# A change to a kernel

A Trainium2 kernel in raw Bass. Each change is traced through the code before it is run; then its result is given, and at the end why.

## The inputs

From the reference program:

~~~python
D_MODEL = 1024
BATCH = 1
SEQ = 512
DEPTH = 1
HEAD_DIM = 64
NA_HEADS = 8
NA_WIDTH = NA_HEADS * HEAD_DIM
NA_ROWS = 8
NA_COLS = 16
GRID_W = 64
DIL_PAIRS = ((128, 1), (512, 4), (2048, 16))
NB_GROUPS = len(DIL_PAIRS)
NB_HEADS_PER_GROUP = 4
NB_HEADS = NB_GROUPS * NB_HEADS_PER_GROUP
NB_WIDTH = NB_HEADS * HEAD_DIM
ALIBI_MAX_EXP = 8.0
LOCAL_QBLOCK = 64
D_FF = 2816
N_IN = 3 * NA_WIDTH + 3 * NB_WIDTH + 2 * D_MODEL
NORM_EPS = 1e-6
ATTN_SCALE = HEAD_DIM ** -0.5
DEPTH_2 = 2
CHUNK = 64
Q_BLOCK = 128
N_MIXERS = 4
GW = D_MODEL // N_MIXERS
HG = GW // HEAD_DIM
CG = GW // HG
DQ = HEAD_DIM // 2
RW_DECAY_RANK = 32
RW_A_RANK = 32
RW_GATE_RANK = 64
RW_GN_EPS = 64e-5
SG_CHUNK = 128
FFN_CONV = 3
ROPE_THETA = 10000.0
EPS = 1e-6
NEG_INF = -1e30
A_SIZES = [GW, GW, GW, RW_DECAY_RANK, RW_A_RANK, RW_GATE_RANK]
B_SIZES = [GW, GW, GW]
C_SIZES = [GW, GW]
D_SIZES = [GW, GW, GW, HG]
GROUP_COLS = [sum(A_SIZES), sum(B_SIZES), sum(C_SIZES), sum(D_SIZES)]
def setup_inputs(seed=0):
    out = dict(first_inputs(seed))
    for name, value in second_inputs(seed + 1).items():
        if name != "x":
            out[name + "_2"] = value
    return out
def setup_inputs(seed=0):
    import zlib
    import numpy as np
    out = dict(_drawn_inputs(seed))
    spreads = {}
    factors = {'ffn2_post_g': 3.532,
     'ada_b_2': 2.67,
     'norm1_g_2': 4.674,
     'norm2_g_2': 4.237,
     'rw_w0_2': 4.168,
     'rw_w_up_2': 4.879,
     'rw_a0_2': 8.0,
     'rw_k_k_2': 200.0,
     'rw_k_a_2': 8.0,
     'rw_ln_g_2': 64.0,
     'rw_ln_b_2': 200.0,
     'df_lam_q1_2': 43.882,
     'df_lam_k1_2': 42.815,
     'df_lam_q2_2': 8.0,
     'df_lam_k2_2': 64.0,
     'df_q_g_2': 8.0,
     'df_k_g_2': 8.0,
     'df_sub_g_2': 200.0,
     'sg_b_2': 23.163,
     'sg_ln_g_2': 35.69,
     'sg_ln_b_2': 64.0,
     'fx_q_g_2': 67.842,
     'fx_k_g_2': 65.933,
     'fx_f_b_2': 34.454,
     'ffn_conv_b_2': 22.806}
    for name, (base, spread) in spreads.items():
        noise = np.random.default_rng([zlib.crc32(name.encode()), seed]).standard_normal(out[name].shape)
        drawn = base * np.exp(spread * noise) if base else spread * noise
        out[name] = jnp.asarray(drawn.astype(out[name].dtype))
    for name, factor in factors.items():
        out[name] = (out[name] * factor).astype(out[name].dtype)
    return out
~~~

## The kernel

This version passes the check below. Parts that the changes do not touch are left out, as marked.

~~~python
from contextlib import ExitStack, contextmanager
import numpy as np
import concourse.bass as bass
from concourse import mybir
F32 = mybir.dt.float32
F32R = mybir.dt.float32r
ALU = mybir.AluOpType
ACT = mybir.ActivationFunctionType
AX = mybir.AxisListType
P = 128
T = 512
NT = T // P
D = 1024
KD = D // P
FF = 2816
KF = FF // P
HD = 64
EPS = 1e-6
NEG = -1e30
RAW = 4
HI = 4
LO = 2
PRIME = 64
AHEAD = 2
BT = 896
class Counts:
    def __init__(self, known):
        self.known, self.names, self.value = known, {}, {}
        self.scope, self.stream, self.now = "", "", 0
    def bind(self, sems):
        self.sems = sems
    def of(self, stream, i, name):
        return f"{stream}.{i}/{name}"
    def turn(self, stream, i):
        self.stream, self.now = stream, i
    @contextmanager
    def layer(self, l):
        self.scope = f"L{l}."
        yield l
        self.scope = ""
    def mark(self, sem, name):
        self.value[sem] = self.value.get(sem, PRIME) + 1
        self.names[self.scope + name] = (sem, self.value[sem])
        if self.stream:
            self.names[self.scope + self.of(self.stream, self.now, name)] = (sem, self.value[sem])
        return self.sems[sem], 1
    def done(self, name, back=0):
        if not self.known or back > self.now:
            return self.sems["pe"], PRIME
        full = self.scope + name
        if self.stream:
            turn = self.scope + self.of(self.stream, self.now - back, name)
            full = turn if turn in self.known else full
        sem, value = self.known[full if full in self.known else name]
        return self.sems[sem], value
    def mine(self, sem):
        return self.sems[sem], self.value.get(sem, PRIME)
def pack(w):
    a, b = w.shape
    return w.reshape(a // P, P, b // P, P).transpose(2, 1, 0, 3).reshape(b // P, P, a)
def by_time(x, n):
    return x[:, n * P:n * P + P]
def grid_order(x):
    return x.rearrange("p (r n c) -> p r n c", n=NT, c=16)
def block_order(x):
    return x.rearrange("p (n r c) -> p r n c", n=NT, c=16)
def by_class(x, n):
    return x.rearrange("p (i r) -> p r i", r=NT)[:, n, :]
def columns(v):
    return np.asarray(v).reshape(-1, P).T
class Stream:
    def __init__(self, name, first, passes, chunks, per_layer=0):
        self.name, self.first, self.passes, self.chunks = name, first, passes, chunks
        self.body, self.per_layer = len(chunks), per_layer
        assert passes == 1 or self.body % RAW == 0
        self.end = first + passes * self.body
    def number(self, i, j, layer):
        return i * self.body + (self.first + j) + (layer * self.per_layer if self.per_layer else 0)
    def turn(self, i, j, layer):
        return i * (self.body // RAW) + (self.first + j) // RAW + (
            layer * (self.per_layer // RAW) if self.per_layer else 0)
class Machine:
    def __init__(self, nc, ctx, m):
# ... lines 84 to 90 stand in the diff
        self.landed = [sem(f"weights_landed{s}") for s in range(RAW)]
        self.hi_made, self.lo_made = sem("weight_hi_made"), sem("weight_lo_made")
        self.chunk_done = sem("chunk_multiplied")
        self.const_landed = sem("constants_landed")
        self.x_landed, self.stored = [sem(f"x_landed{q}") for q in range(4)], sem("output_stored")
        self.c_landed = sem("c_landed")
# ... lines 97 to 112 stand in the diff
        self.top += -(-size // 32) * 32
        assert self.top <= self.nc.sbuf_usable_end, (name, self.top)
        return t
    def need(self, eng, *names):
        for name in names:
            eng.wait_ge(*self.m.done(name))
    def alias(self, name, shape, dt, offset):
        return self.nc.alloc_sbuf_tensor_at(name, shape, dt, offset=offset)
    def sp_stream(self, sp, s, arrays, layer=0, part=None, after=None, each=None, late=None):
        def one(i, j):
            arr, per, off, kt = s.chunks[j]
            slot = (s.first + j) % RAW
            sp.wait_ge(self.lo_made, s.number(i, j, layer) + (PRIME + 1 - RAW))
            index = i * per + off
            if s.per_layer:
                index = index + layer * (arrays[arr].shape[0] // 2)
            sp.dma_start(self.raw[slot][:, 0:kt * P], arrays[arr][index]).then_inc(self.landed[slot], 16)
            if after is not None and j == 3:
                after(i)
            if late is not None and j == 7:
                late(i)
            if each is not None and i == 0:
                each(j)
        if part is None:
            self.run(sp, s, one)
        elif part == "head":
            self.run(sp, s, one, 0, 1)
        else:
            self.run(sp, s, one, 1)
    def run(self, eng, s, one, first=0, after=None):
        for i in range(first, s.passes if after is None else after):
            self.m.turn(s.name, i)
            for j in range(s.body):
                one(i, j)
        self.m.turn("", 0)
    def act_hi(self, act, s, i, j, layer=0):
        slot = (s.first + j) % RAW
        act.wait_ge(self.landed[slot], s.turn(i, j, layer) * 16 + 16)
        act.wait_ge(self.chunk_done, s.number(i, j, layer) + (PRIME + 1 - HI))
        act.activation(self.whi[slot][:, :], self.raw[slot][:, :], ACT.Copy).then_inc(self.hi_made, 1)
    def pool_stream(self, pool, s, layer=0, part=None, head=0):
        def one(i, j):
            kt = s.chunks[j][3]
            slot, lo = (s.first + j) % RAW, (s.first + j) % LO
            pool.wait_ge(self.hi_made, s.number(i, j, layer) + (PRIME + 1))
            pool.wait_ge(self.chunk_done, s.number(i, j, layer) + (PRIME + 1 - LO))
            pool.tensor_tensor(self.wlo[lo][:, 0:kt * P], self.raw[slot][:, 0:kt * P],
                               self.whi[slot][:, 0:kt * P].bitcast(F32), ALU.subtract).then_inc(self.lo_made, 1)
        if part is not None:
            for j in part:
                one(0, j)
        else:
            for j in range(head, s.body):
                one(0, j)
            self.run(pool, s, one, 1)
    def chunk_ready(self, eng, s, i, j, layer=0):
        eng.wait_ge(self.chunk_done, s.number(i, j, layer) + (PRIME + 1))
    def pe_tile(self, pe, s, j, k, bank, hi, lo, first, last):
        wh, wl = self.whi[(s.first + j) % RAW], self.wlo[(s.first + j) % LO]
        b = slice(k * P, k * P + P)
        pe.matmul(bank[:, :], wh[:, b], hi[:, k, :], start=first, stop=False)
        pe.matmul(bank[:, :], wh[:, b], lo[:, k, :], start=False, stop=False)
        return pe.matmul(bank[:, :], wl[:, b], hi[:, k, :], start=False, stop=last)
    def pe_chunk(self, pe, s, i, j, bank, hi, lo, layer=0, first=True, last=True, tiles=None, order=None):
        order = range(s.chunks[j][3]) if order is None else order
        pe.wait_ge(self.lo_made, s.number(i, j, layer) + (PRIME + 1))
        for n, k in enumerate(order):
            if tiles is not None:
                for name in [tiles(k)] if isinstance(tiles(k), str) else tiles(k):
                    pe.wait_ge(*self.m.done(name))
            ins = self.pe_tile(pe, s, j, k, bank, hi, lo, first and n == 0, last and n == len(order) - 1)
        ins.then_inc(self.chunk_done, 1)
    def pe_two(self, pe, s, banks, hi, lo, layer, tiles, lag=3, sums=None):
        for k in range(KD + lag):
            if k < KD:
                if k == 0:
                    pe.wait_ge(self.lo_made, s.number(0, 0, layer) + (PRIME + 1))
                pe.wait_ge(*self.m.done(tiles(k)))
# ... lines 191 to 193 left out
            if sums is not None and k >= lag:
                self.square_sum_pe(pe, sums, self.first_squares, k - lag)
# ... lines 196 to 200 left out
    def rms_act(self, act, nm, src, ready, sq=None, landed=None):
        m, sq = self.m, self.sq if sq is None else sq
        for k in range(KD):
# ... lines 204 to 207 left out
            if k == 0:
                act.activation(self.tmp[2][:, 0:1], self.eps, ACT.Sqrt).then_inc(*m.mark("act", f"{nm}.table"))
            act.activation(sq[:, k, :], src[:, k, :], ACT.Square).then_inc(*m.mark("act", f"{nm}.sq{k}"))
        act.wait_ge(*m.done(f"{nm}.sum{KD - 1}"))
        act.activation(self.tmp[2][:, 0:P], self.bank[7][:, 0:P], ACT.Sqrt, bias=self.eps, scale=1.0 / D).then_inc(*m.mark("act", f"{nm}.std"))
    def rms_pe(self, pe, nm, sq=None):
# ... lines 214 to 236 left out
    def post_dve(self, dve, nm, gain, half, h=None, h_gain=None):
# ... lines 238 to 251 left out
    def bare_act(self, act, nm, ready, gain, landed=None, weights=None):
# ... lines 253 to 262 left out
    def bare_std_act(self, act, nm):
        m = self.m
        act.wait_ge(*m.done(f"{nm}.sum{KD - 1}"))
        act.activation(self.tmp[2][:, 0:P], self.bank[7][:, 0:P], ACT.Sqrt, bias=self.eps, scale=1.0 / D).then_inc(*m.mark("act", f"{nm}.std"))
# ... lines 267 to 270 left out
    def pre_dve(self, dve, nm, gain, source=lambda x: x, target=lambda x: x):
# ... lines 272 to 281 left out
    def pre_act(self, act, nm, source=lambda x: x, target=lambda x: x):
# ... lines 283 to 307 left out
class Unit:
    def __init__(self, queries, pieces, sums, chunks):
        self.queries, self.pieces, self.sums, self.chunks = queries, pieces, sums, chunks
        self.wide = pieces[-1].at + pieces[-1].wide
class PairAttention:
    def __init__(self, mc, nm, units, q, k, v, z, pt, turned, o_banks, evac, q_ready, v_ready, hi, lo, staged):
        self.mc, self.nm, self.units = mc, nm, units
# ... lines 315 to 323 left out
    def pe(self, pe):
        mc, m, nm, units = self.mc, self.mc.m, self.nm, self.units
# ... lines 326 to 350 left out
        def values(n):
# ... lines 352 to 365 left out
            for par in range(2):
                factor = mc.inv[:, 2 * (n % 4) + par:2 * (n % 4) + par + 1].to_broadcast([P, HD])
# ... lines 368 to 380 left out
        mc, m, nm = self.mc, self.mc.m, self.nm
# ... lines 382 to 393 left out
    def act(self, act):
        mc, m, nm = self.mc, self.mc.m, self.nm
        for n in self.steps(4):
            if n < self.count:
                w = self.units[n].wide
                for par in range(2):
# ... lines 400 to 402 left out
                    act.activation(z, z, ACT.Exp, bias=mc.negmax[:, s:s + 1], scale=-1.0,
                                   accum_out=mc.sums[:, s:s + 1]).then_inc(*m.mark("act", f"{nm}.e{n}.{par}"))
# ... lines 405 to 417 left out
    def dve(self, dve):
        mc, m, nm = self.mc, self.mc.m, self.nm
        def rows(n):
            u = self.units[n]
            for par in range(2):
# ... lines 423 to 425 left out
                for k, (first, last, table, scale) in enumerate(u.sums):
# ... lines 427 to 429 left out
                    low = mc.negmax if len(u.sums) == 1 else mc.lows
                    c = s if len(u.sums) == 1 else 2 * s + k
# ... lines 432 to 435 left out
                if len(u.sums) == 2:
                    dve.wait_ge(*m.mine("dve"))
                    dve.tensor_tensor(mc.negmax[:, s:s + 1], mc.lows[:, 2 * s:2 * s + 1], mc.lows[:, 2 * s + 1:2 * s + 2],
                                      ALU.min).then_inc(*m.mark("dve", f"{nm}.z{n}.{par}"))
        def invert(n):
# ... lines 441 to 443 left out
            dve.reciprocal(mc.inv[:, s:s + 2], mc.sums[:, s:s + 2]).then_inc(*m.mark("dve", f"{nm}.r{n}"))
# ... lines 445 to 453 left out
        mc, m, nm = self.mc, self.mc.m, self.nm
# ... lines 455 to 469 left out
class Project:
    def __init__(self, mc, stream, hi, lo, ready, put, order=lambda j, x: x, scale=lambda j: 1.0, blocks=False, tiles=None):
        self.tiles = tiles
        self.mc, self.s, self.hi, self.lo, self.ready, self.put = mc, stream, hi, lo, ready, put
        self.order, self.scale, self.blocks = order, scale, blocks
    def pe(self, pe, layer=0):
# ... lines 476 to 481 left out
        if s.passes == 1:
            if self.tiles is not None:
                self.mc.pe_two(pe, s, self.mc.bank, self.hi, self.lo, layer, self.tiles)
            for j in range(2 if self.tiles is not None else 0, s.body):
# ... lines 486 to 493 left out
        s, mc, m = self.s, self.mc, self.mc.m
# ... lines 495 to 519 left out
    def __init__(self, mc, stream, hi, lo, ready, v, groups, second=()):
        self.mc, self.s, self.hi, self.lo, self.ready, self.v, self.groups = mc, stream, hi, lo, ready, v, groups
        self.second = second
    def pe(self, pe, layer=0):
        s, mc, m = self.s, self.mc, self.mc.m
# ... lines 525 to 543 left out
        s, mc, m = self.s, self.mc, self.mc.m
# ... lines 545 to 576 left out
        s, mc, m, b = self.s, self.mc, self.mc.m, self.block
# ... lines 578 to 587 left out
        s, mc, m, b = self.s, self.mc, self.mc.m, self.block
# ... lines 589 to 598 left out
        self.mc, self.s, self.ready, self.block = mc, stream, ready, block
    def pe(self, pe, layer):
        s, mc, m = self.s, self.mc, self.mc.m
# ... lines 602 to 626 left out
        s, mc, m, v = self.s, self.mc, self.mc.m, self.block.v3
# ... lines 628 to 638 left out
        s, mc, m, v = self.s, self.mc, self.mc.m, self.block.v3
# ... lines 640 to 651 left out
        self.mc, self.nm, self.first, self.ready, self.ada = mc, nm, first, ready, ada
        self.begun = False
    def sp(self, sp, i):
        mc, m = self.mc, self.mc.m
# ... lines 656 to 662 left out
        mc, m = self.mc, self.mc.m
# ... lines 664 to 672 left out
class FeedForward:
    def __init__(self, mc, nm, first, ready, ada=(None, None), norm=None):
        self.mc, self.nm, self.ready, self.norm = mc, nm, ready, norm
# ... lines 676 to 683 left out
        self.mc.sp_stream(sp, self.up, arrays, after=lambda i: self.ada_up.sp(sp, i) if i else None, each=begin)
# ... lines 685 to 690 left out
        self.mc.sp_stream(sp, self.down, arrays, after=rows, late=late)
# ... lines 692 to 694 left out
    def pe(self, pe):
        mc, m, nm = self.mc, self.mc.m, self.nm
        tiles = lambda k: f"{self.ready}{k}"
        def up(i, j):
            pe.wait_ge(*m.done(f"{nm}.{'mul' if j % 2 else 'half'}{j // 2}", back=1))
            if i == 0 and j < 2:
                if j == 0:
                    mc.pe_two(pe, self.up, mc.bank, mc.hh, mc.hl, 0, tiles, sums=self.norm)
# ... lines 703 to 718 left out
        mc, m, nm = self.mc, self.mc.m, self.nm
# ... lines 720 to 740 left out
        mc, m, nm = self.mc, self.mc.m, self.nm
# ... lines 742 to 771 left out
class ConvFeedForward(FeedForward):
# ... lines 773 to 782 left out
    def pe(self, pe, layer):
        mc, m, nm = self.mc, self.mc.m, self.nm
        tiles = lambda k: f"{self.ready}{k}"
        def up(i, j):
            pe.wait_ge(*m.done(f"{nm}.tap0{j}", back=1))
            if i == 0 and j < 2:
                if j == 0:
                    mc.pe_two(pe, self.up, mc.bank, mc.hh, mc.hl, layer, tiles)
                return
            mc.pe_chunk(pe, self.up, i, j, mc.bank[j], mc.hh, mc.hl, layer)
        mc.run(pe, self.up, up)
        pe.wait_ge(*m.done(m.of(self.up.name, self.up.passes - 2, f"{nm}.alo1")))
        def down(i, j):
            o, part = divmod(j, 3)
            if part == 0:
                pe.wait_ge(*m.done(f"{nm}.f{o}", back=1))
            if part == 2:
                pe.wait_ge(*m.done(f"{nm}.alo1"))
            mc.pe_chunk(pe, self.down, i, j, mc.bank[o], mc.ah[:, part * 8:, :], mc.al[:, part * 8:, :],
                        layer, first=part == 0, last=part == 2)
        mc.run(pe, self.down, down)
    def act(self, act, layer):
        mc, m, nm = self.mc, self.mc.m, self.nm
        def up(i, j):
            q = j // 2
            mc.act_hi(act, self.up, i, j + AHEAD, layer)
            mc.chunk_ready(act, self.up, i, j, layer)
            act.wait_ge(*m.done(f"{nm}.mul{q}", back=1))
            act.wait_ge(*m.done(f"{nm}.silu{q}", back=1))
            act.activation(mc.tmp[j][:, :], mc.bank[j][:, :], ACT.Identity, scale=self.column("tap2", i * 4 + j), bias=self.column("conv_b", i * 4 + j)).then_inc(*m.mark("act", f"{nm}.tap2{j}"))
            if j % 2:
                act.wait_ge(*m.done(f"{nm}.tap0{j}"))
                act.wait_ge(*m.done(f"{nm}.mul{q}", back=1))
                act.activation(mc.tmp[4 + q][:, :], mc.tmp[j][:, :], ACT.Silu).then_inc(*m.mark("act", f"{nm}.silu{q}"))
                act.wait_ge(*m.done(f"{nm}.mul{q}"))
                act.activation(mc.ah[:, i * 2 + q, :], mc.tmp[6 + q][:, :], ACT.Copy).then_inc(*m.mark("act", f"{nm}.ahi{q}"))
        mc.run(act, self.up, up)
        def down(i, j):
            mc.act_hi(act, self.down, i, j + AHEAD, layer)
        mc.run(act, self.down, down)
    def dve(self, dve, layer):
        mc, m, nm = self.mc, self.mc.m, self.nm
        def up(i, j):
            q = j // 2
            t = mc.tmp[j]
            dve.wait_ge(*m.done(f"{nm}.tap2{j}"))
            for back in (1, 2):
                dve.scalar_tensor_tensor(t[:, back:T], mc.bank[j][:, 0:T - back], self.column(f"tap{2 - back}", i * 4 + j), t[:, back:T], ALU.mult, ALU.add).then_inc(*m.mark("dve", f"{nm}.tap{2 - back}{j}"))
                dve.wait_ge(*m.mine("dve"))
            if j % 2:
                dve.wait_ge(*m.done(f"{nm}.silu{q}"))
                dve.wait_ge(*m.done(f"{nm}.alo{q}", back=1))
                dve.tensor_tensor(mc.tmp[6 + q][:, :], mc.tmp[j - 1][:, :], mc.tmp[4 + q][:, :], ALU.mult).then_inc(*m.mark("dve", f"{nm}.mul{q}"))
                dve.wait_ge(*m.done(f"{nm}.ahi{q}"))
                dve.tensor_tensor(mc.al[:, i * 2 + q, :], mc.tmp[6 + q][:, :], mc.ah[:, i * 2 + q, :].bitcast(F32), ALU.subtract).then_inc(*m.mark("dve", f"{nm}.alo{q}"))
        mc.run(dve, self.up, up)
        def down(i, j):
            o, part = divmod(j, 3)
            if part == 2:
                mc.chunk_ready(dve, self.down, i, j, layer)
                xs = mc.x[:, i * 4 + o, :]
                dve.scalar_tensor_tensor(xs, mc.bank[o][:, :], self.gate(i * 4 + o), xs, ALU.mult, ALU.add).then_inc(*m.mark("dve", f"{nm}.f{o}"))
        mc.run(dve, self.down, down)
        dve.wait_ge(*m.mine("dve"))
LAYER_COLUMNS = [("norm1", 8), ("norm2", 8), ("ada_b", 48), ("mu", 7), ("w0", 2), ("a0", 2), ("k_k", 2),
                 ("k_a", 2), ("r_k", 2), ("ln_g", 2), ("ln_b", 2), ("df_k_g", 1), ("df_q_g", 1), ("sub_g", 1),
                 ("fx_k_g", 1), ("fx_q_g", 1), ("f_b", 1), ("fl_a", 1), ("fl_b", 1), ("tap0", 44), ("tap1", 44), ("tap2", 44),
                 ("conv_b", 44), ("gn_eps", 1), ("gn_none", 1), ("gn_top", 1), ("lam", 128), ("lambda_init", 1), ("one_minus_init", 1)]
LAYER_AT = {}
for _n, _w in LAYER_COLUMNS:
    LAYER_AT[_n] = sum(w for _, w in LAYER_COLUMNS[:len(LAYER_AT)])
LAYER_WIDTH = sum(w for _, w in LAYER_COLUMNS)
SHARED = [("causal", T), ("near", T), ("inv_strict16", 64), ("inv_strict16_t", 64), ("upper32", 64), ("upper64", 64),
          ("upper", 64), ("upper_eye", 64), ("eye2", 64), ("tril_t", P), ("sel32", 32), ("head_window", 38), ("exp32", P),
          ("exp64", P)]
CH = 64
class SecondBlock:
    def __init__(self, mc, ins, first, n_layer=2):
        self.mc, self.m, self.ins, self.n_layer = mc, mc.m, ins, n_layer
        nc = mc.nc
        area, size = mc.area, T * 4
        at = lambda nm, shape, tiles, dt=F32: mc.alias(nm, shape, dt, area + int(tiles * size))
        hat = lambda nm, shape, tiles, dt=F32: mc.alias(nm, shape, dt, mc.places["h_hi"] + int(tiles * size))
        self.pj = at("projected", [P, 18, T], 0)
        self.v3 = at("v3", [P, NT, 768], 18)
        base = 24
        self.A, self.KK, self.Ld, self.Lc = (at(n, [P, 2, T], base + 2 * k) for k, n in
                                             enumerate(("a_gate", "kk", "log_decay", "log_cum")))
        self.rw_slots(at, hat, lambda nm, shape, tiles: mc.alias(nm, shape, F32, mc.places["tmp0"] + tiles * size))
        self.squares = at("squares", [P, 8, T], 32)
        self.cos, self.sin = at("cos", [P, T], 22), at("sin", [P, T], 23)
        self.F = mc.sbuf("forget_sum", [P, T])
        self.pick = mc.alias("pick", [P, 4, P], F32R, mc.places["forget_sum"])
        self.FH = mc.alias("forget_hi", [P, T], F32R, mc.places["tmp6"])
        self.FR = at("forget_rows", [P, T], 17, F32R)
        self.rows = [at(f"rows{i}", [P, 2, 2, T], base + 2 + 4 * i) for i in range(3)]
        self.probs = [mc.alias(f"probs{i}_2", [P, 2, T], F32, mc.places[n]) for i, n in enumerate(("w_lo1", "tmp4"))]
        self.OF = at("fx_out", [P, 2, T], 4)
        self.OA = mc.alias("products_and_factors", [P, 2, 2 * P], F32, mc.places["tmp7"])
        self.DO = at("df_out", [P, 2, T], base + 14)
        self.units = [(kind, p, t) for kind in ("df", "fx") for p in range(2) for t in (range(NT) if p == 0 else reversed(range(NT)))]
        self.sgw = mc.alias("sg_weights", [P, 4, P], F32, mc.places["silu_c"])
        self.sgrow = mc.alias("sg_rows", [P, 2, 256], F32, mc.places["silu_c"] + T * 4)
        self.sgb = mc.sbuf("sg_bias", [P, 2, P])
        self.lora = mc.sbuf("lora", [P, 256])
        self.bn = mc.sbuf("bn", [P, NT, 8])
        self.lc = mc.sbuf("layer_columns", [P, LAYER_WIDTH])
        self.mod = mc.sbuf("mod", [P, 48])
        self.gain = mc.sbuf("gains", [P, 16])
        self.ka1 = mc.sbuf("one_minus_ka", [P, 2])
        self.lamc = mc.sbuf("lam", [P, 16])
        self.mu1 = mc.sbuf("one_minus_mu", [P, 8])
        self.wl = mc.sbuf("decay_of_chunk", [P, 16])
        width = sum(w for _, w in SHARED)
        start = 2 * KF * size - width * 4
        start -= start % 32
        assert start >= (base + 16) * size, start / size
        self.shared = mc.alias("shared", [P, width], F32, area + start)
        self.sh, o = {}, 0
        for n, w in SHARED:
            self.sh[n] = self.shared[:, o:o + w]
            o += w
        self.sh["sel64"] = self.sh["head_window"][:, 6:38]
        self.b64, self.rot = (mc.mats[:, k * P:k * P + P] for k in (4, 6))
        per = 100
        S_ = lambda nm, f, passes, chunks: Stream(nm, f, passes, chunks, per)
        self.s_a = S_("l.pa", first, 1, [("l_fm", 18, j, KD) for j in range(18)])
        self.s_c = S_("l.pc", self.s_a.end, 1, [("l_tm", 6, j, KD) for j in range(6)])
        self.s_o = S_("l.wo", self.s_c.end, 1, [("l_wo", 8, j, KD) for j in range(8)])
        pj, v3 = self.pj, self.v3
        self.p_a = LayerProject(mc, self.s_a, lambda k: f"l1.h{k}", self)
        self.p_c = LayerTokens(mc, self.s_c, self.p_a.done(), self)
        self.ff = ConvFeedForward(mc, "l.ff", self.s_o.end, "l2.h", per, self.col,
                                  lambda k: self.mod[:, bass.ds(k + 40, 1)])
        assert self.ff.end - first == per
    def col(self, name, k=0):
        a = LAYER_AT[name] + k
        return self.lc[:, a:a + 1] if isinstance(a, int) else self.lc[:, bass.ds(a, 1)]
    def pt_(self, j, rows=slice(0, P)):
        return self.pj[rows, j, :]
    def sp_columns(self, sp, l):
        m, mc, ins = self.m, self.mc, self.ins
        if l:
            for q in range(2):
                sp.wait_ge(*m.done(f"L0.l.ff.alo{q}"))
            sp.wait_ge(*m.done("L0.l.ff.ahi1"))
        for dst, src in ((self.lc[:, :], ins["l_columns"][l]), (self.lora[:, :], ins["l_lora"][l])):
            sp.dma_start(dst, src).then_inc(mc.layer_landed, 16)
    def sp_all(self, sp):
        m, mc, ins = self.m, self.mc, self.ins
        for l in range(self.n_layer):
            def constants(j):
                if j == 3:
                    for q in range(4):
                        sp.wait_ge(*m.done(f"L0.l.ff.f{q}" if l else f"ff2.f{q}"))
                    for dst, src in ((self.shared[:, :], ins["shared"]), (self.cos[:, :], ins["cos"]), (self.sin[:, :], ins["sin"]),
                                     (self.sgw[:, :, :], ins["l_sgw"][l]), (self.sgrow[:, :, :], ins["l_sgrow"][l]),
                                     (self.sgb[:, :, :], ins["l_sgb"][l])):
                        sp.dma_start(dst, src).then_inc(mc.late_landed, 16)
            with m.layer(l):
                mc.sp_stream(sp, self.s_a, ins, l, each=constants)
# ... lines 944 to 952 left out
        m, mc = self.m, self.mc
# ... lines 954 to 962 left out
    def dve_all(self, dve):
        m, mc, col, pj = self.m, self.mc, self.col, self.pj
        tt, ts, stt = dve.tensor_tensor, dve.tensor_scalar, dve.scalar_tensor_tensor
        MU, AD, SU = ALU.mult, ALU.add, ALU.subtract
        for l in range(self.n_layer):
          with m.layer(l):
            dve.wait_ge(mc.layer_landed, l * 32 + 32)
            tt(self.mod[:, :], mc.mod_all[:, l * 48:l * 48 + 48], self.lc[:, LAYER_AT["ada_b"]:LAYER_AT["ada_b"] + 48], AD).then_inc(*m.mark("dve", "vector"))
            dve.wait_ge(*m.mine("dve"))
            for b in range(2):
                sc = self.mod[:, 24 * b + 8:24 * b + 16]
# ... lines 974 to 984 left out
            la = LAYER_AT["lam"]
# ... lines 986 to 994 left out
            def wo(i, j):
                mc.chunk_ready(dve, self.s_o, i, j, l)
                xs = mc.x[:, j, :]
                stt(xs, mc.bank[j % 4][:, :], self.mod[:, j + 16:j + 17], xs, MU, AD).then_inc(*m.mark("dve", f"l.wo.out{j}"))
# ... lines 999 to 1003 left out
    def rw_slots(self, at, hat, own):
# ... lines 1005 to 1009 left out
        self.X, self.vt, self.bt, self.kt = hat("kk_and_bmv", wide, 0), hat("v_tok", two, 4), hat("b_tok", two, 6), hat("k_tok", two, 8)
        self.N, self.NT, self.TM = hat("mat_N", two, 10), hat("mat_NT", two, 12), hat("mat_TM", two, 14)
# ... lines 1012 to 1015 left out
        self.GH, self.PT, self.Q = hat("g_and_h", wide, 10), at("mat_PT", two, 34), at("mat_Q", two, 36)
        self.R1, self.DW, self.S = hat("r_new", two, 14), own("decay_diag", two, 2), own("states", two, 4)
        self.Y = at("y", two, base)
    def rw_prep_dve(self, dve, j, l):
        m, mc, col = self.m, self.mc, self.col
# ... lines 1021 to 1094 left out
    def rw_prep_act(self, act, j):
        m, mc, col, pj = self.m, self.mc, self.col, self.pj
# ... lines 1097 to 1118 left out
        elif j == 13:
            act.wait_ge(*m.done("dfp.sum"))
            act.wait_ge(*m.done("rw.kkn1"))
            act.activation(mc.tmp[6][:, :], mc.bank[6][:, :], ACT.Sqrt, bias=mc.eps).then_inc(*m.mark("act", "dfp.std"))
# ... lines 1123 to 1142 left out
    def rw_prep_pe(self, pe, j, l):
        m, mc, pj, lo = self.m, self.mc, self.pj, self.lora
        mm = lambda out, a, b: pe.matmul(out, a, b, start=True, stop=True)
        cols = lambda k: slice(k * P, k * P + P)
        if j == 8:
# ... lines 1148 to 1151 left out
            for k in range(2):
                x = mm(mc.bank[6 + k][:, :], lo[0:32, cols(k)], pj[0:32, 6, :])
            x.then_inc(*m.mark("pe", "rw.lora_w"))
        elif j == 10:
            for k in range(2):
                pe.wait_ge(*m.done(f"rw.kstd{k}"))
                x = mm(mc.bank[4 + k][:, :], lo[32:64, cols(k)], pj[32:64, 6, :])
# ... lines 1159 to 1175 left out
        m, mc, pj, lo = self.m, self.mc, self.pj, self.lora
# ... lines 1177 to 1195 left out
    def v_prep_act(self, act, j):
        m, mc, pj = self.m, self.mc, self.pj
        if j == 0:
# ... lines 1199 to 1202 left out
            act.activation(pj[:, 6, :], mc.bank[4][:, :], ACT.Sqrt, bias=mc.eps).then_inc(*m.mark("act", "fxp.std"))
# ... lines 1204 to 1209 left out
    def v_prep_dve(self, dve, j):
        m, mc, col = self.m, self.mc, self.col
# ... lines 1212 to 1251 left out
        elif j == 4:
# ... lines 1253 to 1275 left out
            stt(L(15), L(10), col("gn_none"), col("gn_eps"), MU, AD).then_inc(*m.mark("dve", "df.eps"))
    def rw_pe(self, pe):
        m, mc = self.m, self.mc
# ... lines 1279 to 1382 left out
    def rw_act(self, act):
        m, mc, col = self.m, self.mc, self.col
# ... lines 1385 to 1408 left out
        act.activation(self.bn[:, :, 0:1], self.bn[:, :, 7:8], ACT.Sqrt, bias=mc.eps).then_inc(*m.mark("act", "sg.std"))
# ... lines 1410 to 1427 left out
        m, mc = self.m, self.mc
# ... lines 1429 to 1456 left out
        m, mc, col = self.m, self.mc, self.col
# ... lines 1458 to 1529 left out
    def mix_pe(self, pe):
        m, mc, pj, U = self.m, self.mc, self.pj, self.units
# ... lines 1532 to 1557 left out
        def values(n):
# ... lines 1559 to 1566 left out
            for par in range(2):
                f = mc.lows[:, 8 + n % 4 * 2 + par:9 + n % 4 * 2 + par] if kind == "df" else mc.inv[:, n % 4 * 4 + par:n % 4 * 4 + par + 1]
# ... lines 1569 to 1612 left out
    def mix_act(self, act):
        m, mc, pj, U = self.m, self.mc, self.pj, self.units
        need = lambda *names: mc.need(act, *names)
        copy = lambda dst, src, name: act.activation(dst, src, ACT.Copy).then_inc(*m.mark("act", f"mx.{name}"))
        for n in range(20):
            if n < 16:
                kind, p, t = U[n]
                for r in range(4 if kind == "df" else 2):
# ... lines 1621 to 1623 left out
                    act.activation(z, z, ACT.Exp, bias=mc.negmax[:, s:s + 1], scale=-1.0,
                                   accum_out=mc.sums[:, s:s + 1]).then_inc(*m.mark("act", f"mx.e{n}.{r}"))
# ... lines 1626 to 1658 left out
    def mix_dve(self, dve):
        m, mc, col, pj, U = self.m, self.mc, self.col, self.pj, self.units
# ... lines 1661 to 1665 left out
        for n in range(19):
            if 2 <= n < 18 and U[n - 2][0] == "df":
# ... lines 1668 to 1670 left out
                for par in range(2):
                    z, r = self.rows[i % 3], i % 4 * 2 + par
                    stt(z[:, par, 0, 0:wd], z[:, par, 1, 0:wd], mc.lows[:, r:r + 1], z[:, par, 0, 0:wd], MU, AD).then_inc(*m.mark("dve", f"mx.w{i}.{par}"))
            if 1 <= n < 17:
# ... lines 1675 to 1677 left out
                dve.reciprocal(mc.inv[:, s:s + wide], mc.sums[:, s:s + wide]).then_inc(*m.mark("dve", f"mx.r{i}"))
                if wide == 4:
                    dve.wait_ge(*m.done(f"mx.r{i}"))
                    pairs = lambda x: x[:, s:s + 4].rearrange("p (a c) -> p c a", c=2)
                    stt(mc.lows[:, i % 4 * 2:i % 4 * 2 + 2], pairs(mc.sums)[:, 0, :], self.lamc[:, 3:4], pairs(mc.inv)[:, 1, :], MU, MU).then_inc(*m.mark("dve", f"mx.ratio{i}"))
            if n < 16:
# ... lines 1684 to 1687 left out
                for r in range(4 if kind == "df" else 2):
# ... lines 1689 to 1693 left out
                    dve.tensor_tensor_reduce(self.rows[n % 3][:, par, c, 0:wd], bank[:, 0:wd], table,
                                             -(HD // 2) ** -0.5 if kind == "df" else -HD ** -0.5, 3e38, AD, ALU.min,
                                             mc.negmax[:, s:s + 1]).then_inc(*m.mark("dve", f"mx.z{n}.{r}"))
# ... lines 1697 to 1733 left out
        own()
    def mix_pool(self, pool):
        m, mc, pj, U = self.m, self.mc, self.pj, self.units
        need = lambda *names: mc.need(pool, *names)
        def lo(k, src, hi, name):
            need(hi)
            pool.tensor_tensor(mc.hl[:, k, :], src, mc.hh[:, k, :].bitcast(F32), ALU.subtract).then_inc(*m.mark("pool", name))
        factor = lambda n: mc.lows[:, 8 + n % 4 * 2:10 + n % 4 * 2]
        pairs = lambda x, n: x[:, n % 4 * 4:n % 4 * 4 + 4].rearrange("p (a c) -> p c a", c=2)
        def out(n):
            kind, p, t = U[n]
            need(f"mx.oa{n}")
            o = (self.DO if kind == "df" else self.OF)[:, p, t * P:t * P + P]
            pool.tensor_tensor(o, self.OA[:, (n + 1) % 2, 0:P], self.OA[:, (n + 1) % 2, P:2 * P], ALU.mult).then_inc(*m.mark("pool", f"mx.o{n}"))
        def fine(n):
            _, p, t = U[n]
            need(f"mx.xhi{n}")
            q = slice(t * P, t * P + P)
            pool.tensor_tensor(mc.hl[:, 6 + p, q], self.OF[:, p, q], mc.hh[:, 6 + p, q].bitcast(F32), ALU.subtract).then_inc(*m.mark("pool", f"mx.xlo{p}"))
        for n in range(20):
            if n < 8:
                need(f"mx.r{n}", *([f"mx.v{n - 4}"] if n >= 4 else []))
                pool.tensor_scalar(factor(n), pairs(mc.inv, n)[:, 0, :], self.lamc[:, 8:9], None, ALU.mult).then_inc(*m.mark("pool", f"mx.f{n}"))
            if n in (5, 7):
                k = (n - 5) // 2
                need(f"mx.mixed{k}")
                pool.tensor_tensor(pj[:, 15 + k, :], pj[:, 15 + k, :], self.OF[:, k, :], ALU.mult).then_inc(*m.mark("pool", f"mx.sg{k}"))
            if 3 <= n < 19:
                out(n - 3)
            if n in (9, 10):
                lo(4 + n - 9, pj[:, 15 + n - 9, :], f"mx.shi{n - 9}", f"mx.slo{n - 9}")
            if n >= 12:
                fine(n - 4)
    def act_all(self, act):
        m, mc, col, pj = self.m, self.mc, self.col, self.pj
        for l in range(self.n_layer):
          with m.layer(l):
            before = (lambda k: "L0." + m.of("l.ff.down", k // 4, f"l.ff.f{k % 4}")) if l else (lambda k: f"p4.x{k}")
            mc.rms_act(act, "l1", mc.x, before)
            mc.shifted_act(act, "l1", lambda k: self.gain[:, k:k + 1], lambda k: self.mod[:, k:k + 1])
            act.wait_ge(*m.done("l.mu1"))
            self.p_a.act(act, l)
            self.p_c.act(act, l)
            self.rw_act(act)
            self.mix_act(act)
            def wo(i, j):
                mc.act_hi(act, self.s_o, i, j + AHEAD, l)
            mc.run(act, self.s_o, wo)
            mc.rms_act(act, "l2", mc.x, lambda k: f"l.wo.out{k}", self.squares)
            mc.shifted_act(act, "l2", lambda k: self.gain[:, 8 + k:9 + k], lambda k: self.mod[:, 24 + k:25 + k])
            self.ff.act(act, l)
    def pe_all(self, pe):
        m, mc, pj = self.m, self.mc, self.pj
        mm = lambda out, a, b, start=True, stop=True, **kw: pe.matmul(out, a, b, start=start, stop=stop, **kw)
        for l in range(self.n_layer):
          with m.layer(l):
            mc.rms_pe(pe, "l1")
            pe.wait_ge(mc.layer_landed, l * 32 + 32)
            self.p_a.pe(pe, l)
            self.p_c.pe(pe, l)
            self.rw_pe(pe)
            self.mix_pe(pe)
            mixed = [f"mx.{n}lo{k}" for n in "ydsx" for k in range(2)]
            def wo(i, j):
                if j >= 4:
                    pe.wait_ge(*m.done(f"l.wo.out{j - 4}"))
                mc.pe_chunk(pe, self.s_o, i, j, mc.bank[j % 4], mc.hh, mc.hl, l,
                            tiles=None if j else lambda k: mixed[k], order=(4, 5, 6, 0, 1, 2, 3, 7))
            mc.run(pe, self.s_o, wo)
            mc.rms_pe(pe, "l2", self.squares)
            self.ff.pe(pe, l)
PARTS = (1, 2)
def build(nc, ins, out, known):
    m = Counts(known)
# ... lines 1808 to 1822 stand in the diff
        mc.ada = [mc.alias(f"ada{k}", [P, D], F32, mc.places[f"tmp{4 + 2 * k}"]) for k in range(2)]
# ... lines 1824 to 1831 stand in the diff
            area = mc.area
        else:
            area = mc.top
        at = lambda nm, shape, dt, tiles: mc.alias(nm, shape, dt, area + int(tiles * tile_bytes))
        assert area + 2 * KF * tile_bytes <= nc.sbuf_usable_end, area
        mc.ah = at("hidden_hi", [P, KF, T], F32R, 0)
        mc.first_squares = at("first_squares", [P, KD, T], F32, 30)
        mc.factor = second.F if second is not None else mc.sbuf("factor", [P, T])
        mc.al = at("hidden_lo", [P, KF, T], F32R, KF)
        oah, oal = at("oa_hi", [P, 4, T], F32R, 0), at("oa_lo", [P, 4, T], F32R, 4)
        ka, qa, va = at("k_a", [P, 4, T], F32, 8), at("q_a", [P, 4, T], F32, 12), at("v_a", [P, NT, 512], F32, 16)
        table_a = at("table_a", [P, 8, 896], F32, 20)
        obl, obh = at("ob_lo", [P, 6, T], F32R, 8), at("ob_hi", [P, 6, T], F32R, 17)
        qb, kb, vb = at("q_b", [P, 6, T], F32, 11), at("k_b", [P, 6, T], F32, 20), at("v_b", [P, NT, 768], F32, 26)
        own = lambda nm, shape, tile: mc.alias(nm, shape, F32, mc.places["tmp0"] + int(tile * tile_bytes))
        z_a = [own(f"rows_a{s}", [P, 2, 384], 1.5 * s) for s in range(3)]
        pt_a = own("probs_a", [P, 2, 384], 4.5)
        z_b = [own("rows_b0", [P, 2, 768], 0), own("rows_b1", [P, 2, 768], 3), at("rows_b2", [P, 2, 768], F32, 36.25)]
        pt_b = at("probs_b", [P, 2, 768], F32, 39.25)
        table_b, table_c = at("table_b", [P, NT, T], F32, 32), own("table_c", [P, 4, 256], 6)
        mh, ml = at("merged_hi", [P, KD, T], F32R, 26), at("merged_lo", [P, KD, T], F32R, 34)
        col = lambda name, k: mc.cols[:, ins["where"][name] + k:ins["where"][name] + k + 1]
        passes = KF // 2
        up = passes * 4
        ada = [Modulation(mc, n, f, ready, ins["ada"]) for n, f, ready in (
            ("ada1.", -4, "n1.h7"), ("ada2.", up - 4, "ada1.3"), ("ada3.", up, "ada2.3"),
            ("ada4.", up + 4, "n3.h7"), ("ada5.", 2 * up + 4, "ada4.3"))]
        ff1 = FeedForward(mc, "ff1", 0, "n1.h", (ada[0], (ada[1], ada[2])), "n1")
        a_kq = Stream("a.kq", ff1.end, 1, [("w_akq", 8, j, KD) for j in range(8)])
        a_v = Stream("a.v", a_kq.end, 1, [("w_av", 4, j, KD) for j in range(4)])
        b_kq = Stream("b.kq", a_v.end, 1, [("w_bkq", 12, j, KD) for j in range(12)])
        b_v = Stream("b.v", b_kq.end, 1, [("w_bv", 6, j, KD) for j in range(6)])
        gates = Stream("gate", b_v.end, KD, [("w_ga", 1, 0, KD), ("w_gb", 1, 0, KD), ("w_ba", 1, 0, 4), ("w_bb", 1, 0, 6)])
        w_out = Stream("wo", gates.end, 1, [("w_out", 8, j, KD) for j in range(8)])
        ff2 = FeedForward(mc, "ff2", w_out.end, "n3.h", (ada[3], (ada[4],)), "n3")
        turn_by = lambda j: "dve" if j % 2 else "act"
        whole = slice(0, T)
        pa_kq = Project(mc, a_kq, mc.hh, mc.hl, [],
                        lambda i, j: ((qa if j // 4 else ka)[:, j % 4, :], turn_by(j)),
                        scale=lambda j: HD ** -0.5 if j // 4 else 1.0, tiles=lambda k: f"n2.h{k}")
        pa_v = ProjectTokens(mc, a_v, mc.hh, mc.hl, pa_kq.done(), va, [(4, 0, 4, 512, 0, by_time)])
        near = []
        for p in range(4):
            for t, (c0, c1, at_) in enumerate(((0, 2, 0), (0, 3, 256), (1, 4, 256), (2, 4, 640))):
                keys, w = slice(c0 * P, c1 * P), (c1 - c0) * P
                n = len(near)
                piece = Piece(p, keys, 0, w, [n % 2 * 2, n % 2 * 2 + 1], 0)
                rows = lambda par, p=p, at_=at_, w=w: table_a[:, 2 * p + par, at_:at_ + w]
                near.append(Unit(slice(t * P, t * P + P), [piece], [(0, 0, rows, (-1.0, -1.0))],
                                 [[(c - c0, c, p * P) for c in range(c0, c1)]]))
        def near_out(n, bank):
            p, t = divmod(n, NT)
            return by_time(oah[:, p, :], t), bank[:, 0:P]
        a_att = PairAttention(mc, "aatt", near, qa, ka, va, z_a, pt_a, lambda par, i: (4 + par, i * P), [6, 7],
                              [("pt0.", "act", 4, lambda w: pt_a[:, 0, 0:w], lambda b, w: b[:, 0:w], (0,)),
                               ("pt1.", "dve", 5, lambda w: pt_a[:, 1, 0:w], lambda b, w: b[:, 0:w], (1,))],
                              pa_kq.done(), pa_v.done(), near_out, lambda n: by_time(oal[:, n // NT, :], n % NT),
                              [at(f"staged_a{k}", [P, 2 * P], F32, 34 + k) for k in range(2)])
        slot = lambda j: (j // 2) + (j % 2) * 3
        pb_kq = Project(mc, b_kq, mc.hh, mc.hl, [],
                        lambda i, j: (kb[:, slot(j), :] if j < 2 else
                                      (qb if j // 6 else kb)[:, slot(j % 6), :].rearrange("p (r i) -> p r i", r=NT), turn_by(j)),
                        order=lambda j, x: x if j < 2 else x.rearrange("p (i r) -> p r i", r=NT),
                        scale=lambda j: 1.0 if j < 6 else col("q_scale", j % 2) if j < 8 else -HD ** -0.5)
        pb_v = ProjectTokens(mc, b_v, mc.hh, mc.hl, pb_kq.done(), vb,
                             [(0, 0, 4, 512, 0, by_class), (4, 4, 6, 256, 512, by_time)])
        far = []
        for pi in range(2):
            for r in range(NT):
                own_keys = slice(r * P, r * P + P)
                pieces = [Piece(3 * pi, whole, 0, T, [0, 2], 0), Piece(3 * pi + 1, own_keys, T, P, [1, 3], 0),
                          Piece(3 * pi + 2, own_keys, T + P, P, [1, 3], P)]
                band = lambda par, r=r: table_b[:, r, :]
                slopes = [float(2.0 ** (-8.0 * (2 * pi + par + 1) / 12)) for par in range(2)]
# ... lines 1906 to 1911 left out
        b_att = PairAttention(mc, "batt", far, qb, kb, vb, z_b, pt_b,
# ... lines 1913 to 1920 left out
                              [at("staged_b0", [P, T], F32, 42.25), mc.alias("staged_b1", [P, T], F32, mc.places["forget_sum"])])
# ... lines 1922 to 2046 left out
        def pe_first(pe):
# ... lines 2048 to 2064 left out
            def product(i, j):
# ... lines 2066 to 2069 left out
                mc.pe_chunk(pe, w_out, i, j, mc.bank[j % 4], mh, ml, tiles=None if j else lambda k: ["gate.lo"] if k == KD - 1 else [])
# ... lines 2071 to 2076 left out
        def _(sp):
            xt = ins["x"].rearrange("(k p) t -> p k t", p=P)
            sp.dma_start(mc.cols[:, :], ins["columns"]).then_inc(mc.const_landed, 16)
# ... lines 2080 to 2154 left out
def shared_constants():
    out = {}
    inv = 1.0 / (10000.0 ** (np.arange(0, 32, 2, dtype=np.float32) / 32))
    ang = np.arange(T, dtype=np.float32)[:, None] * inv[None, :].astype(np.float32)
# ... lines 2159 to 2176 left out
def pack_moving(w):
    n = w.shape[1]
    wide = lambda x, per: x.reshape(KD // per, per, P, x.shape[1]).transpose(0, 2, 1, 3).reshape(KD // per, P, D)
    return np.concatenate([wide(w[:, 0:512], 2)] + ([wide(w[:, 512:768], 4)] if n > 512 else []))
def layout_second(a, d):
# ... lines 2182 to 2213 left out
    for l in range(2):
        c = {"norm1": columns(b("norm1_g")[l]), "norm2": columns(b("norm2_g")[l]), "ada_b": columns(b("ada_b")[l]),
             "mu": columns(b("rw_mu")[l]), "w0": columns(b("rw_w0")[l]), "a0": columns(b("rw_a0")[l]),
             "k_k": columns(b("rw_k_k")[l]), "k_a": columns(b("rw_k_a")[l]),
             "r_k": columns(b("rw_r_k")[l].reshape(-1)), "ln_g": columns(b("rw_ln_g")[l]),
             "ln_b": columns(b("rw_ln_b")[l]), "df_k_g": np.tile(b("df_k_g")[l], 4)[:, None],
# ... lines 2220 to 2224 left out
        halves = lambda v: columns(v).reshape(P, 2, KF).transpose(0, 2, 1).reshape(P, 2 * KF)
# ... lines 2226 to 2232 left out
        lam = np.concatenate([b(f"df_lam_{x}")[l] for x in ("q1", "k1", "q2", "k2")])
        c["lam"] = np.broadcast_to(lam, (P, 128))
# ... lines 2235 to 2239 left out
def layout(a):
# ... lines 2241 to 2261 left out
    cols, where, at = [], {}, 0
    for n in ("ffn1_pre_g", "ffn1_post_g", "mix_pre_g", "mix_post_g", "ffn2_pre_g", "ffn2_post_g"):
        c = columns(np.asarray(a[n])[0])
        where[n], at = at, at + c.shape[1]
        cols.append(c)
    where["q_scale"], at = at, at + 2
    cols.append(np.repeat(-HD ** -0.5 * np.exp2(8.0 * (np.arange(4) + 1) / 12).reshape(2, 2).T, HD, axis=0))
    cols.append(np.full((P, 1), EPS, np.float32))
    d["columns"] = np.concatenate(cols, 1)
# ... lines 2271 to 2282 left out
def kernel(**inputs):
# ... lines 2284 to 2287 left out
    for _ in range(2):
        nc = bacc.Bacc("TRN2", target_bir_lowering=False, num_devices=1)
        ins = {n: nc.dram_tensor(f"in_{n}", v.shape, F32, kind="ExternalInput").ap() for n, v in arrays.items()}
# ... lines 2291 to 2296 left out
~~~

## The check

Each version is built for the chip and then run in the instruction-level simulator with its race detector on. The run must end, and the outputs must be finite and agree with the reference within bounds. A version can fail by a data race, a semaphore race, a deadlock, NaN or inf, wrong values, a read of memory that it has not written, or a refusal by the build. The simulator fills memory that was never written with NaN and refuses most reads of bytes that still belong to an earlier tile. The race detector takes semaphore waits and drains, with what follows from them, as order. Queue order serves between TensorE's matmuls and transposes, except in the row-tile case below; on another engine it does not order a compute instruction's write after an earlier compute instruction's read, whatever the distance. It also counts as data races, when nothing orders them, two engines on one PSUM bank and 32-partition quadrant, reads included; two matmuls from different row tiles of one tiling mode into one bank and quadrant; and two Pool instructions in which different Q7 cores both read or both write the same 16 partitions, the cores being counted from each operand's start partition. A wait on an engine's compute instruction covers its earlier compute instructions. Most reads of SBUF or PSUM bytes last written under another tensor's name are refused, padding included.

## Change 1, to the kernel above

~~~diff
--- before.py
+++ after.py
@@ -84,7 +84,7 @@
         self.nc, self.m = nc, m
         self.base = -(-nc.sbuf_base // 32) * 32
         self.top = self.base
-        self.places = {}
+        self.places, self.early = {}, {}
         self.ctx = ctx
         sem = lambda n: ctx.enter_context(nc.semaphore(n))
         self.sems = {n: sem(n + "_done") for n in ("pe", "act", "dve", "pool")}
@@ -97,16 +97,24 @@
         self.table_landed = [sem(f"table_landed{s}") for s in range(2)]
         m.bind(self.sems)
         self.bank = [ctx.enter_context(nc.psum_tensor(f"bank{b}", [P, 512], F32)) for b in range(8)]
+        self.place_early(("layer_columns", LAYER_WIDTH), ("mod", 48), ("gains", 16), ("one_minus_ka", 2))
         self.x = self.sbuf("x", [P, KD, T])
         self.hh = self.sbuf("h_hi", [P, KD, T], F32R)
+        self.place_early(("negmax", 32), ("sums", 32), ("inv", 32), ("lows", 16), ("lam", 16))
         self.hl = self.sbuf("h_lo", [P, KD, T], F32R)
         self.raw = [self.sbuf(f"raw{s}", [P, KD * P]) for s in range(RAW)]
         self.whi = [self.sbuf(f"w_hi{s}", [P, KD * P], F32R) for s in range(HI)]
         self.wlo = [self.sbuf(f"w_lo{s}", [P, KD * P], F32R) for s in range(LO)]
         self.tmp = [self.sbuf(f"tmp{s}", [P, T]) for s in range(8)]
+        assert all(self.places[n] % 64 == 0 for n in ("h_hi", "h_lo", "raw0", "w_hi0", "w_lo0", "tmp0"))
         self.f = self.alias("f", [P, KD, T], F32, self.places["h_lo"])
         self.sq = self.alias("h_squares", [P, KD, T], F32, self.places["h_hi"])
+    def place_early(self, *columns):
+        for name, n in columns:
+            self.early[name] = self.sbuf(name, [P, n])
     def sbuf(self, name, shape, dt=F32):
+        if name in self.early:
+            return self.early[name]
         size = int(np.prod(shape[1:])) * 4
         t = self.nc.alloc_sbuf_tensor_at(name, shape, dt, offset=self.top)
         self.places[name] = self.top
@@ -1808,15 +1816,15 @@
     with ExitStack() as ctx:
         mc = Machine(nc, ctx, m)
         ncol = ins["columns"].shape[1]
-        mc.cols = mc.sbuf("columns", [P, ncol])
         nmat = ins["matrices"].shape[1]
         mc.mats = mc.sbuf("matrices", [P, nmat])
         mc.ident, mc.ones = mc.mats[:, 0:P], mc.mats[:, P:2 * P]
-        mc.eps = mc.cols[:, ncol - 1:ncol]
         mc.negmax, mc.sums, mc.inv = (mc.sbuf(n, [P, 32]) for n in ("negmax", "sums", "inv"))
         mc.lows = mc.sbuf("lows", [P, 16])
         mc.mod_all = mc.sbuf("mod_all", [P, 96])
         mc.silu_c, mc.ada_sum = mc.sbuf("silu_c", [P, D]), mc.sbuf("ada_sum", [P, 4])
+        mc.cols = mc.sbuf("columns", [P, ncol])
+        mc.eps = mc.cols[:, ncol - 1:ncol]
         mc.layer_landed, mc.late_landed = (
             ctx.enter_context(nc.semaphore(n)) for n in ("layer_landed", "late_landed"))
         mc.ada_landed = [ctx.enter_context(nc.semaphore(f"ada_landed{k}")) for k in range(2)]
@@ -1824,8 +1832,8 @@
         tile_bytes = T * 4
         second = None
         if 2 in PARTS:
-            mc.area = mc.top + 4 * (T + 2 * P + 256 + 32 + LAYER_WIDTH + 48 + 16 + 2 + 16 + 8 + 16) + 32 * 12
-            mc.area -= mc.area % 32
+            mc.area = mc.top + 4 * (T + 2 * P + 256 + 32 + 8 + 16)
+            mc.area += -mc.area % 128 + 64
             second = SecondBlock(mc, ins, 206 if 1 in PARTS else 0)
             assert mc.top <= mc.area
             second.first_end = (206 if 1 in PARTS else 0) + 200
~~~

### Trace

1. Hunks in order.
- `self.early = {}` is added to the Machine.
- `place_early(("layer_columns", ...), ("mod", 48), ("gains", 16), ("one_minus_ka", 2))` runs before `x`.
- `place_early(("negmax", 32), ("sums", 32), ("inv", 32), ("lows", 16), ("lam", 16))` runs between `h_hi` and `h_lo`.
- A new assert asks that six places be multiples of 64.
- `sbuf` returns the early tensor when its name is already placed.
- `columns` moves after `ada_sum`, and `mc.eps` moves with it.
- `mc.area` reserves fewer bytes and is rounded to 64 modulo 128.
- No semaphore, bank or instruction changes; only SBUF addresses do.

2. Is `place_early` legal where it is called? It calls `self.sbuf(name, [P, n])` while the name is not yet in `early`, so the tensor is allocated and then stored. `self.top`, `self.nc` and `self.places` are set by then, and `LAYER_WIDTH` is a module name defined before `build` runs. The later requests have the same shapes: `[P, LAYER_WIDTH]`, `[P, 48]`, `[P, 16]`, `[P, 2]`, `[P, 32]` three times, `[P, 16]` twice. All are F32. Each name keeps one tensor.

3. Does the alignment assert hold? LAYER_WIDTH sums to 402: 16 + 48 + 7 + 14 (seven pairs, w0 to ln_b) + 8 singles (df_k_g to fl_b) + 176 + 3 + 128 + 2 = 402. That is 1608 bytes, padded to 1632. With 192 for `mod`, 64 for `gains` and 32 for `one_minus_ka`, the first group is 1920 = 30 * 64 bytes. `x` and `h_hi` are 16384 bytes each. The second group is 128 * 3 + 64 * 2 = 512 bytes. The stages `raw`, `w_hi`, `w_lo` are 4096 bytes each. So all six places are multiples of 64 if `self.base` is one. `base` is rounded to 32 from `nc.sbuf_base`, whose value is not printed; nothing printed shows a refusal.

4. Does the smaller area still hold what is allocated before it? Names left for SecondBlock are `forget_sum` 2048, `sg_bias` 1024, `lora` 1024, `bn` 128, `one_minus_mu` 32, `decay_of_chunk` 64, which make 4320. The reservation is 4 * (512 + 256 + 256 + 32 + 8 + 16) = 4320, plus at least 64. `assert mc.top <= mc.area` closes it.

5. Does the area end grow? Formerly the reserve after top was 6256 + 384 = 6640, less at most 31. Now 1984 bytes were moved early and the reserve is at most 4320 + 191, so at most 6495 against at least 6609. The end moves down, so `area + 2 * KF * tile_bytes` still fits.

6. Which aliases lean on two tensors being neighbours? `alias` takes a raw offset and checks no tensor's extent.
- `sg_rows` at `silu_c + T * 4`: 2048 + 2048 lies within the 4096 bytes of `silu_c`.
- `probs1_2` at `tmp4` covers tmp4 and tmp5, still adjacent.
- `own(...)` arrays count from `tmp0`, and the eight tmp tiles remain contiguous.
- `f` starts at `h_lo` and is 8 tiles; `h_squares` starts at `h_hi` and is 8 tiles. Both fit.
- `hat` is `mc.alias(nm, shape, dt, mc.places["h_hi"] + int(tiles * size))` with `size = T * 4` = 2048. It is used with tiles 0, 4, 6, 8, 10, 12, 14.

7. Does `hat` stay inside `h_hi`? `h_hi` holds KD * 2048 = 16384 bytes, tiles 0 to 7. The entry at 8, `self.kt = hat("k_tok", two, 8)`, begins at `h_hi` + 16384. Before the change that was the first byte of `h_lo`, since 16384 is a multiple of 32 and `h_lo` came directly after. Now that byte is the first byte of `negmax`.

8. The map from `h_hi` + 16384 onwards: `negmax` 0-127, `sums` 128-255, `inv` 256-383, `lows` 384-447, `lam` 448-511, and `h_lo` from 512. `k_tok` covers 0-4095 if `two` spans the two tiles that its neighbours' spacing leaves; the line defining `two` is left out. Any `k_tok` of at least 512 bytes per partition lies over all five columns. The arrays at 10, 12 and 14 fall in `h_lo`, shifted by 512, and the last ends 512 bytes before the end of `h_lo`, which harms no bounds.

9. Do live values sit in those five columns while `k_tok` is in use? `negmax`, `sums`, `inv` and `lows` in the second block are written afresh in the mixing: `mx.z` writes `negmax`, `accum_out` writes `sums`, `mx.r` writes `inv`, `mx.ratio` and `mx.f` write `lows`. They are produced and read inside mix, after rw, so an earlier overwrite by `k_tok` is harmless for them. `lam` differs.

10. When is `lam` written and read? In `dve_all`, `la = LAYER_AT["lam"]` stands at the head of each layer, next to the gains; the writes of the columns read below are left out. Two of the reads are printed: `stt(mc.lows[...], pairs(mc.sums)[:, 0, :], self.lamc[:, 3:4], ...)` in `mix_dve`, and `pool.tensor_scalar(factor(n), pairs(mc.inv, n)[:, 0, :], self.lamc[:, 8:9], ...)` in `mix_pool`. The sequence printed for act and pe is `p_a`, `p_c`, `rw`, `mix`, and `k_tok` belongs to rw, between the two. Layer 0 therefore runs: lambda into `lam`, then the rw keys into `k_tok`, whose bytes 448-511 are floats 112-127 of its first row, then mix unit 0.

11. What does unit 0 read? `mx.f0` reads `lamc[:, 8:9]`, byte 480 of the span, and `mx.ratio0` reads `lamc[:, 3:4]`, byte 460. Both were last written as `k_tok`. The check refuses most reads of bytes last written under another tensor's name. Were it not refused, key values would replace lambda and the outputs would be wrong.

12. Could an unordered access be met first? `mx.z0` writes `negmax` over `k_tok` after a bank filled by the PE, and PE completion in program order, as the Trainium skill's TensorE page states for matmuls, covers the PE reads of `k_tok` in rw. Any reads by other engines would stand in left-out lines; no race is shown. In part 1 `k_tok` is not in use.

13. Weighing: the space, shapes and alignment close; the columns between `h_hi` and `h_lo` break the contiguity that `hat` relies on. The clobbered `lam` is met in layer 0 on any schedule, provided the left-out lambda lines come before rw, as their place suggests. A race on the overlaid columns ranks second, wrong values third. The forecast is a refused read of `lam` bytes last written as `k_tok`.

Verdict before the run: it reads memory that it has not written, or goes out of bounds (chance of passing: 4 in 100).

### Result

The version read memory that it had not written, or went out of bounds.

~~~text
RuntimeError: Attempt to read data for sbuf tensor lam_59 (id: 16) accessed memory that's potentially conflicting with
  - k_tok_103 (line 128, 
~~~

## Trying a fix

Steps 7 to 11 found it: `lam_59` is read where `k_tok_103` was written. The second `place_early` parts `h_hi` from `h_lo`, which `hat` spans. The message is cut after "line 128". A place before `x` also restores the old contiguous run from `x` to `tmp7`.

~~~diff
--- before.py
+++ after.py
@@ -99,7 +99,7 @@
         self.bank = [ctx.enter_context(nc.psum_tensor(f"bank{b}", [P, 512], F32)) for b in range(8)]
         self.place_early(("layer_columns", LAYER_WIDTH), ("mod", 48), ("gains", 16), ("one_minus_ka", 2))
+        self.place_early(("negmax", 32), ("sums", 32), ("inv", 32), ("lows", 16), ("lam", 16))
         self.x = self.sbuf("x", [P, KD, T])
         self.hh = self.sbuf("h_hi", [P, KD, T], F32R)
-        self.place_early(("negmax", 32), ("sums", 32), ("inv", 32), ("lows", 16), ("lam", 16))
         self.hl = self.sbuf("h_lo", [P, KD, T], F32R)
         self.raw = [self.sbuf(f"raw{s}", [P, KD * P]) for s in range(RAW)]
~~~

With `h_lo` again 16384 bytes after `h_hi`, `k_tok` starts at `h_lo` and misses all five columns. The moved group is 512 bytes, so the 64-byte assert and the area total stay as they were. Every early column now precedes `x`. The remaining risk is a left-out alias that relied on the old order after `tmp7` or on the old area padding; the printed aliases fit their tensors, so that risk is small. Chance of passing: 93 in 100.

The patched version passed the check.

The run confirms that the overlap is gone; the patched version was not run on a chip. The patch cures the fault and adds no order. It gives up the group's place between `h_hi` and `h_lo`; after `h_lo` is another candidate, untested. The forecast's "the printed aliases fit their tensors" is false: `probs1_2` starts at `tmp4` and covers `tmp5` too, and `k_tok` starts past `h_hi`.

## Why change 1 failed

The deciding rule comes from the check: most reads of bytes last written under another tensor's name are refused. `alias` checks no tensor's extent, so only the allocation of `h_lo` directly after `h_hi` protected these lines before the change; the five columns lay elsewhere.

If the lambda writes precede rw, as is likely, a chip would by the code's addresses be harmed as well: key values would stand where lambda is read, giving wrong outputs (not run).

The trace in hindsight. Steps 7 and 8 decided it, and their sums hold: 8 * 2048 = 16384 and 3 * 128 + 64 = 448. Also recounted: `LAYER_WIDTH` 402, groups of 1920 and 512 bytes, the reservation 4320, and reads at bytes 460 and 480.

Steps 8, 9 and 10 leaned on left-out lines: step 8 took the extent of `two` from the spacing of its neighbours, step 9 took the other four columns to carry nothing across rw, and step 10 took the lambda writes to precede rw. The message confirms that `k_tok` and `lam` conflict, but does not name the reading instruction.

The patched version's pass, with both groups before `x`, also settles step 3's doubt about `nc.sbuf_base`: the two groups are multiples of 64 bytes, so the alignment assert rests on the same base. Step 12's possible race was not reported.

To carry over. When a change inserts an allocation between two buffers, look for aliases that count from a buffer before the insertion and reach past its start, and list which new tensors now lie under them and when those are last written and read.
